# A change to a kernel

A Trainium2 kernel in Tile. Each change is traced through the code before it is run; then its result is given, and at the end why.

## The inputs

From the reference program:

~~~python
D_MODEL = 2048
BATCH = 1
SEQ = 256
DEPTH = 2
EPS = 1e-6
D_A = D_MODEL // 2
CONV_WIDTH = 31
D_B = D_MODEL // 2
CHUNK = 128
HEAD_DIM_B = 128
N_HEADS_B = D_B // HEAD_DIM_B
D_IN_AB = 2 * D_A + 2 * D_B
POOL_WINDOWS = (2, 4, 8, 16)
N_POOL_GROUPS = len(POOL_WINDOWS)
D_POOL_GROUP = D_MODEL // N_POOL_GROUPS
D_FF = -(-8 * D_MODEL // (3 * 256)) * 256
N_MOD = 6
N_EVEN = (DEPTH + 1) // 2
N_ODD = DEPTH // 2
kernel_name = "hybrid_conv_gmlp_pool_adaln_trunk"
_first_inputs = setup_inputs
_narrow_inputs = setup_inputs
~~~

The reference program's inputs, by name, type and shape:

~~~text
x: float32 [1, 256, 2048]
c: float32 [1, 2048]
ada_w: float32 [2, 2048, 12288]
ada_b: float32 [2, 12288]
norm_mix_g: float32 [2, 2048]
norm_ffn_g: float32 [2, 2048]
ab_w_in: float32 [1, 2048, 4096]
a_conv_w: float32 [1, 31, 1024]
a_conv_b: float32 [1, 1024]
a_norm_g: float32 [1, 1024]
a_norm_b: float32 [1, 1024]
b_norm_g: float32 [1, 1024]
b_norm_b: float32 [1, 1024]
b_w_s: float32 [1, 8, 128, 128]
b_bias: float32 [1, 8, 128]
ab_w_out: float32 [1, 2048, 2048]
pool_w: float32 [1, 4, 512, 512]
pool_scale: float32 [1, 2048]
ffn_w1: float32 [2, 2048, 5632]
ffn_w3: float32 [2, 2048, 5632]
ffn_w2: float32 [2, 5632, 2048]
final_g: float32 [2048]
~~~

## The kernel

This version passes the check below. Parts that the changes do not touch are left out, as marked.

~~~python
from contextlib import ExitStack
import concourse.bass as bass
import concourse.tile as tile
from concourse import mybir
from concourse.masks import make_identity
from concourse._compat import with_exitstack
F32 = mybir.dt.float32
F32R = mybir.dt.float32r
AF = mybir.ActivationFunctionType
ALU = mybir.AluOpType
PSUM = bass.MemoryType.PSUM
P = 128
D = 2048
KT = D // P
T = 256
NB = T // P
DFF = 5632
DH = D // 2
HT = DH // P
CW = 31
# ... lines 21 to 26 stand in the diff
    def __init__(self, ctx, tc, ins, out):
        self.ctx, self.tc, self.nc = ctx, tc, tc.nc
        self.i, self.out = ins, out
        self.bg = []
        self.credit = 0.0
        self.late = []
        def pool(name, bufs, **kw):
            return ctx.enter_context(tc.tile_pool(name=name, bufs=bufs, **kw))
# ... lines 35 to 43 stand in the diff
        self.mmp = pool("mmp", 4, space=PSUM)
        self.tpp = pool("tpp", 2, space=PSUM)
        self.adap = pool("adap", 1, space=PSUM)
        self.msp = pool("msp", 1, space=PSUM)
    def consts(self):
        nc, c = self.nc, self.cpool
# ... lines 50 to 52 left out
        rows = {}
# ... lines 54 to 64 left out
        put("a_b", i["a_norm_b"].rearrange("l (k p) -> (l k) p", p=P), HT)
        put("b_bias", i["b_bias"].rearrange("l h t -> (l h) t"), HT)
        self.x = []
        for b in range(NB):
            xb = self.xpool.tile([P, D], F32, name=f"x{b}")
            nc.sync.dma_start(out=xb, in_=i["x"][0, b * P : (b + 1) * P, :])
            self.x.append(xb)
        self.ident = c.tile([P, P], F32, name="ident")
# ... lines 73 to 99 stand in the diff
        return t
    def split(self, raw, h):
        nc = self.nc
        hi = self.hip.tile([P, 2, 512], F32R, name="hi", tag="hi")
        lo = self.lop.tile([P, 2, 512], F32R, name="lo", tag="lo")
        part = raw[:, 2 * h : 2 * h + 2, :]
# ... lines 106 to 132 stand in the diff
        self.tick()
    def banks(self):
        return [self.mmp.tile([P, 512], F32, name=f"mm{b}", tag="mm") for b in range(NB)]
    def tick(self):
        self.credit += self.rate
        while self.credit >= 1.0 and self.bg:
            self.credit -= 1.0
            self.step()
        if not self.bg:
            self.credit = 0.0
    def step(self):
        try:
            next(self.bg[0])
        except StopIteration:
            self.bg.pop(0)
            if self.bg:
                self.step()
    def finish(self, gens):
        while any(g in self.bg for g in gens):
            self.step()
        self.credit = 0.0
    def add(self, *gens):
        self.bg.extend(gens)
# ... lines 156 to 237 stand in the diff
    def rstd(self, b):
        nc = self.nc
        s = self.wk.tile([P, 1], F32, name="s", tag=f"s{b}")
        nc.vector.tensor_reduce(s, self.ss[b], axis=mybir.AxisListType.X, op=ALU.add)
        m = self.wk.tile([P, 1], F32, name="m", tag=f"m{b}")
        nc.vector.tensor_scalar(m, s, 1.0 / D, EPS, op0=ALU.mult, op1=ALU.add)
        r = self.wk.tile([P, 1], F32, name="r", tag=f"r{b}")
        nc.gpsimd.tensor_tensor(r, m, self.mhalf, op=ALU.pow)
# ... lines 246 to 252 stand in the diff
            nc.tensor.transpose(ps[:, a, :], xr[:, P * a : P * a + P], self.ident)
        return ps
    def act_tiles(self, b, q):
        hi = self.apool.tile([P, 4, P], F32R, name=f"ah{b}{q}")
        lo = self.apool.tile([P, 4, P], F32R, name=f"al{b}{q}")
        return hi, lo
# ... lines 259 to 281 stand in the diff
        for a in range(4):
            nc.tensor.transpose(ps[:, a, :], src[:, P * a : P * a + P], self.ident)
        nc.scalar.copy(hi, ps)
# ... lines 285 to 291 stand in the diff
        if squares:
            self.sumsq(b, q)
    def mixer_ab(self):
        nc, i = self.nc, self.i
        with ExitStack() as s:
# ... lines 297 to 305 stand in the diff
            bg, bb = bgb[:, :DH], bgb[:, DH:]
            raw = self.rawp.tile([P, 4, 512], F32, name="raw", tag="raw")
            ws = raw[:, :2, :].rearrange("p a (h s) -> p (a h) s", s=P)
            nc.sync.dma_start(out=ws, in_=i["b_w_s"][0].rearrange("h t s -> t h s"))
            cwr = raw[:, 2:, :].rearrange("p a n -> p (a n)")
            nc.sync.dma_start(out=cwr[:CW, :], in_=i["a_conv_w"][0])
            nc.gpsimd.affine_select(
                out=ws, in_=ws, compare_op=ALU.is_ge, fill=0.0, base=0,
                pattern=[[0, HT], [-1, P]], channel_multiplier=1,
            )
            for hh in range(2):
                ps = self.tpp.tile([P, 4, P], F32, name="tp", tag="tp")
                for a in range(4):
                    nc.tensor.transpose(ps[:, a, :], ws[:, 4 * hh + a, :], self.ident)
                nc.vector.tensor_copy(wcT[:, 4 * hh : 4 * hh + 4, :], ps)
                ps = self.tpp.tile([P, 4, P], F32, name="tp", tag="tp")
                for a in range(4):
                    k = 4 * hh + a
                    nc.tensor.transpose(ps[:, a, :CW], cwr[:CW, k * P : k * P + P], self.ident[:CW, :CW])
# ... lines 325 to 353 stand in the diff
                            src = aT[:, k, j : j + T]
                            if j == 0:
                                nc.vector.tensor_scalar(
                                    co[:, k, :], src, cw[:, k, 0:1], self.col("conv_b", k),
                                    op0=ALU.mult, op1=ALU.add,
                                )
                            else:
                                nc.vector.scalar_tensor_tensor(
# ... lines 362 to 375 stand in the diff
                    nc.scalar.copy(v[b][:, 512 * q : 512 * q + 512], pv[b])
            for b in range(NB):
                st = self.wk.tile([P, 2, nc.vector.BN_STATS_DIM], F32, name="st", tag="st")
                for q in range(2):
                    nc.vector.bn_stats(out=st[:, q, :], in_=v[b][:, 512 * q : 512 * q + 512])
                mv = self.wk.tile([P, nc.vector.BN_AGGR_DIM], F32, name="mv", tag="mv")
                nc.vector.bn_aggr(out=mv, in_=st)
# ... lines 383 to 390 left out
                    ps = self.tpp.tile([P, 4, P], F32, name="tp", tag="tp")
# ... lines 392 to 400 left out
            mixT = [[None] * NB for _ in range(4)]
            for q in range(2):
                pu = proj(D + 512 * q)
                for b in range(NB):
                    bo = self.wk.tile([P, 512], F32, name="bo", tag="hm")
                    nc.vector.tensor_tensor(bo, v[b][:, 512 * q : 512 * q + 512], pu[b], op=ALU.mult)
                    mixT[2 + q][b] = self.mix_tiles(b, 2 + q)
                    self.late.append(lambda bo=bo, t=mixT[2 + q][b]: self.to_act(bo, *t))
            w_out = i["ab_w_out"][0]
# ... lines 410 to 424 stand in the diff
            mean = p.tile([P, T], F32, name="mean")
            nc.scalar.mul(mean, ms, 1.0 / DH)
            sq = p.tile([P, HT, T], F32, name="sq", tag="v")
# ... lines 428 to 440 stand in the diff
                )
            for q in range(2):
                for b in range(NB):
                    hi, lo = self.mix_tiles(b, q)
                    self.split_act(co[:, 4 * q : 4 * q + 4, b * P : (b + 1) * P], hi, lo)
                    mixT[q][b] = (hi, lo)
            out_half(0)
    def mix_tiles(self, b, q):
# ... lines 449 to 580 stand in the diff
def trunk_kernel(ctx: ExitStack, tc: tile.TileContext, ins, out):
    Trunk(ctx, tc, ins, out).run()
_INS = [
    "x", "c", "ada_w", "ada_b", "norm_mix_g", "norm_ffn_g", "ab_w_in", "a_conv_w", "a_conv_b",
    "a_norm_g", "a_norm_b", "b_norm_g", "b_norm_b", "b_w_s", "b_bias", "ab_w_out", "pool_w",
    "pool_scale", "ffn_w1", "ffn_w3", "ffn_w2", "final_g",
# ... lines 587 to 606 left out
~~~

## The check

Each version is built for the chip and then run in the instruction-level simulator with its race detector on. The run must end, and the outputs must be finite and agree with the reference within bounds. A version can fail by a data race, a semaphore race, a deadlock, NaN or inf, wrong values, a read of memory that it has not written, or a refusal by the build. The simulator fills memory that was never written with NaN and refuses most reads of bytes that still belong to an earlier tile. Tile gives a tile its slot at its first write; tiles of one tag take their slots in the order in which the code first writes them, while other ready work may be reordered; a deadlock over slots is found when the kernel is built.

## Change 1, to the kernel above

~~~diff
--- before.py
+++ after.py
@@ -21,6 +21,8 @@
 PADA = CW - 1
 PADC = 16
 EPS = 1e-6
+RAW, HL = 5, 4
+RATES = 1.0, 0.75, 0.5
 WINDOWS = (2, 4, 8, 16)
 SH1, SC1, G1, SH2, SC2, G2 = range(6)
 class Trunk:
@@ -35,9 +37,9 @@
         self.cpool = pool("const", 1)
         self.xpool = pool("resid", 1)
         self.apool = pool("act", 1)
-        self.rawp = pool("raw", 5)
-        self.hip = pool("whi", 3)
-        self.lop = pool("wlo", 3)
+        self.rawp = pool("raw", RAW)
+        self.hip = pool("whi", HL)
+        self.lop = pool("wlo", HL)
         self.accp = pool("acc", 1)
         self.gp = pool("gate", 2)
         self.wk = pool("work", 2)
@@ -73,27 +75,51 @@
         make_identity(nc, self.ident)
         self.ones = c.tile([P, P], F32, name="ones")
         nc.vector.memset(self.ones, 1.0)
-        self.sel = c.tile([P, 4, P], F32, name="sel")
-        nc.gpsimd.memset(self.sel, 0.0)
-        for j in range(4):
-            nc.gpsimd.memset(self.sel[32 * j : 32 * j + 1, j, :], 1.0)
         self.mhalf = c.tile([P, 1], F32, name="mhalf")
         nc.gpsimd.memset(self.mhalf, -0.5)
-        self.inv = c.tile([P, PADC], F32, name="inv")
-        for t in range(PADC):
-            nc.gpsimd.memset(self.inv[:, t : t + 1], 1.0 / (t + 1))
+        self.pick = c.tile([P, 1], F32, name="pick")
+        nc.gpsimd.memset(self.pick, 0.0)
+        for j in range(4):
+            nc.gpsimd.memset(self.pick[32 * j : 32 * j + 1, :], 1.0)
         ps = self.msp.tile([P, 512], F32, name="ps_c", tag="ms")
         nc.tensor.transpose(ps[:, :P], stage, self.ident)
         cols = c.tile([P, P], F32, name="cols")
         nc.vector.tensor_copy(cols, ps[:, :P])
         self.col = lambda name, k: cols[:, rows[name] + k : rows[name] + k + 1]
         self.cols = lambda name, k, n: cols[:, rows[name] + k : rows[name] + k + n]
+        self.adab = c.tile([P, 2, 6 * KT], F32, name="adab")
+        for l in range(2):
+            st = self.wk.tile([P, P], F32, name="st_b", tag="t", bufs=3)
+            nc.scalar.dma_start(out=st[: 6 * KT, :], in_=i["ada_b"][l].rearrange("(k p) -> k p", p=P))
+            ps = self.msp.tile([P, 512], F32, name="ps_b", tag="ms")
+            nc.tensor.transpose(ps[:, : 6 * KT], st[: 6 * KT, :], self.ident[: 6 * KT, : 6 * KT])
+            nc.vector.tensor_copy(self.adab[:, l, :], ps[:, : 6 * KT])
         self.cond = c.tile([P, KT], F32, name="cond")
         nc.scalar.activation(self.cond, self.cols("c", 0, KT), AF.Silu)
-        self.condb = c.tile([P, KT, 32], F32, name="condb")
-        nc.vector.tensor_copy(self.condb, self.cond.unsqueeze(2).to_broadcast([P, KT, 32]))
+    def bands(self, tiles):
+        nc = self.nc
+        self.band = {}
+        for w, t in zip(WINDOWS, tiles):
+            nc.gpsimd.memset(t[:, :3, :], 1.0 / w)
+            for n in range(w - 1):
+                nc.gpsimd.memset(t[:, 0, n : n + 1], 1.0 / (n + 1))
+            for part, off in ((0, 0), (1, P), (2, 0)):
+                nc.gpsimd.affine_select(
+                    out=t[:, part, :], in_=t[:, part, :], compare_op=ALU.is_ge, fill=0.0,
+                    base=w - 1 - off, pattern=[[-1, P]], channel_multiplier=1,
+                )
+                if part != 1:
+                    nc.gpsimd.affine_select(
+                        out=t[:, part, :], in_=t[:, part, :], compare_op=ALU.is_ge, fill=0.0,
+                        base=0, pattern=[[1, P]], channel_multiplier=-1,
+                    )
+                    nc.gpsimd.tensor_tensor(t[:, part, :], t[:, part, :], self.ident, op=ALU.subtract)
+            self.band[w] = t
+            ps = self.msp.tile([P, P], F32, name="ps_bs", tag="ms")
+            nc.tensor.matmul(ps, self.ones, t[:, 0, :], start=True, stop=True)
+            nc.vector.tensor_copy(t[:, 3, :], ps)
     def load_rows(self, src):
-        t = self.wk.tile([P, 512], F32, name="brow", tag="brow")
+        t = self.wk.tile([P, 512], F32, name="brow", tag="brow", bufs=1)
         self.nc.gpsimd.memset(t, 0.0)
         n = src.shape[0] // 512
         self.nc.sync.dma_start(out=t[0 : 32 * n : 32, :], in_=src.rearrange("(j n) -> j n", n=512))
@@ -106,27 +132,57 @@
         nc.scalar.copy(hi, part)
         nc.vector.tensor_tensor(lo, part, hi.bitcast(F32), op=ALU.subtract)
         return hi, lo
-    def unit(self, w, row0, col0, act, ps, first, last):
-        nc = self.nc
+    def load(self, w, row0, col0):
         raw = self.rawp.tile([P, 4, 512], F32, name="raw", tag="raw")
-        nc.sync.dma_start(
+        self.nc.sync.dma_start(
             out=raw,
             in_=w[row0 : row0 + 512, col0 : col0 + 512].rearrange("(k p) n -> p k n", p=P),
         )
+        return raw
+    def unit(self, w, row0, col0, act, ps, first, last):
+        raw = self.load(w, row0, col0)
         for h in range(2):
             hi, lo = self.split(raw, h)
-            for k in range(2):
-                kk = 2 * h + k
-                for b in range(NB):
-                    ah, al = act[b]
-                    nc.tensor.matmul(ps[b], ah[:, kk, :], hi[:, k, :], start=first and kk == 0, stop=False)
-                    nc.tensor.matmul(ps[b], al[:, kk, :], hi[:, k, :], start=False, stop=False)
-            for k in range(2):
-                kk = 2 * h + k
-                for b in range(NB):
-                    nc.tensor.matmul(
-                        ps[b], act[b][0][:, kk, :], lo[:, k, :], start=False, stop=last and kk == 3
-                    )
+            for b in range(NB):
+                self.products(hi, lo, h, act, b, ps, first)
+            for b in range(NB):
+                self.products_lo(hi, lo, h, act, b, ps, last)
+        self.after_unit()
+    def products(self, hi, lo, h, act, b, ps, first):
+        nc = self.nc
+        for k in range(2):
+            kk = 2 * h + k
+            nc.tensor.matmul(ps[b], act[b][0][:, kk, :], hi[:, k, :], start=first and kk == 0, stop=False)
+            nc.tensor.matmul(ps[b], act[b][1][:, kk, :], hi[:, k, :], start=False, stop=False)
+    def products_lo(self, hi, lo, h, act, b, ps, last):
+        for k in range(2):
+            kk = 2 * h + k
+            self.nc.tensor.matmul(
+                ps[b], act[b][0][:, kk, :], lo[:, k, :], start=False, stop=last and kk == 3
+            )
+    def pair(self, w, cells, ps, first, last):
+        parts = []
+        for row0, col0, act in cells:
+            raw = self.load(w, row0, col0)
+            parts.append([self.split(raw, h) for h in range(2)])
+        for b in range(NB):
+            for u, (_, _, act) in enumerate(cells):
+                for h in range(2):
+                    hi, lo = parts[u][h]
+                    self.products(hi, lo, h, act, b, ps, first and u == 0)
+                    self.products_lo(hi, lo, h, act, b, ps, last and u == 1)
+        self.after_unit()
+        self.tick()
+    def chain(self, w, cells, ps, head=False, tail=False):
+        n, u = len(cells), 0
+        while u < n:
+            if (head and u == 0) or (tail and u == n - 2):
+                self.pair(w, cells[u : u + 2], ps, u == 0, u + 2 == n)
+                u += 2
+            else:
+                self.unit(w, *cells[u], ps, u == 0, u + 1 == n)
+                u += 1
+    def after_unit(self):
         late, self.late = self.late, []
         for f in late:
             f()
@@ -156,82 +212,149 @@
         return gens
     def mod(self, l, v, on_pe, then):
         nc = self.nc
-        br = self.load_rows(self.i["ada_b"][l, v * D : (v + 1) * D])
+        w = self.i["ada_w"][l]
         if on_pe:
             ps = self.adap.tile([P, 512], F32, name="ps_ada", tag="ada")
-        else:
-            acc = self.accp.tile([P, D], F32, name="acc", tag="acc")
-        for k in range(KT):
-            raw = self.rawp.tile([P, 4, 512], F32, name="raw", tag="raw")
-            flat = raw.rearrange("p a n -> p (a n)")
-            nc.sync.dma_start(
-                out=flat, in_=self.i["ada_w"][l, k * P : (k + 1) * P, v * D : (v + 1) * D]
-            )
-            if on_pe:
+            for k in range(KT):
+                raw = self.rawp.tile([P, 4, 512], F32, name="raw", tag="raw")
+                nc.sync.dma_start(
+                    out=raw.rearrange("p a n -> p (a n)"), in_=w[k * P : (k + 1) * P, v * D : (v + 1) * D]
+                )
                 for j in range(4):
                     nc.tensor.matmul(
-                        ps[32 * j : 32 * j + 32, :], self.condb[:, k, :], raw[:, j, :],
-                        start=k == 0, stop=k == KT - 1, skip_group_check=True,
-                    )
-            elif k == 0:
-                nc.vector.tensor_scalar(acc, flat, self.cond[:, 0:1], None, op0=ALU.mult)
-            else:
-                nc.vector.scalar_tensor_tensor(
-                    acc, flat, self.cond[:, k : k + 1], acc, op0=ALU.mult, op1=ALU.add
-                )
-            if k < KT - 1:
-                yield
-        if not on_pe:
-            ps = self.adap.tile([P, 512], F32, name="ps_ada", tag="ada")
-            for j in range(4):
-                nc.tensor.matmul(
-                    ps[32 * j : 32 * j + 32, :], self.ones[:, :32], acc[:, 512 * j : 512 * j + 512],
-                    start=True, stop=True, skip_group_check=True,
-                )
+                        ps[32 * j : 32 * j + 32, :], self.cond[:, k : k + 1].to_broadcast([P, 32]),
+                        raw[:, j, :], start=k == 0, stop=k == KT - 1, skip_group_check=True,
+                    )
+                if k < KT - 1:
+                    yield
+        else:
+            ps = None
+            for hh in range(2):
+                acc = self.accp.tile([P, DH], F32, name="acc", tag="acc")
+                for _ in self.weighed(acc, l, v * D + DH * hh):
+                    yield
+                if ps is None:
+                    ps = self.adap.tile([P, 512], F32, name="ps_ada", tag="ada")
+                for j in range(2):
+                    o = 32 * (2 * hh + j)
+                    nc.tensor.matmul(
+                        ps[o : o + 32, :], self.ones[:, :32], acc[:, 512 * j : 512 * j + 512],
+                        start=True, stop=True, skip_group_check=True,
+                    )
+                if hh == 0:
+                    yield
         rows = self.wk.tile([P, 512], F32, name="rows", tag="rows", bufs=1)
-        nc.vector.tensor_tensor(rows, ps, br, op=ALU.add)
+        nc.vector.tensor_tensor(
+            rows, ps, self.load_rows(self.i["ada_b"][l, v * D : (v + 1) * D]), op=ALU.add
+        )
         then(rows)
         yield
-    def to_cols(self, rows, dst):
-        nc = self.nc
-        ps = self.msp.tile([P, 4, P], F32, name="ps_col", tag="ms")
-        for a in range(4):
-            nc.tensor.transpose(ps[:, a, :], rows[:, P * a : P * a + P], self.ident)
-        nc.vector.tensor_copy(
-            dst.rearrange("p (j a) -> p j a", a=4), ps[:, :, 0:P:32].rearrange("p a j -> p j a")
-        )
+    def weighed(self, acc, l, col0):
+        nc = self.nc
+        for u in range(KT // 2):
+            raw = self.rawp.tile([P, 4, 512], F32, name="raw", tag="raw")
+            r2 = raw.rearrange("p (k a) n -> p k (a n)", k=2)
+            nc.sync.dma_start(
+                out=r2,
+                in_=self.i["ada_w"][l, 2 * u * P : 2 * (u + 1) * P, col0 : col0 + DH].rearrange(
+                    "(k p) n -> p k n", p=P
+                ),
+            )
+            for j in range(2):
+                k = 2 * u + j
+                if k == 0:
+                    nc.vector.tensor_scalar(acc, r2[:, j, :], self.cond[:, 0:1], None, op0=ALU.mult)
+                else:
+                    nc.vector.scalar_tensor_tensor(
+                        acc, r2[:, j, :], self.cond[:, k : k + 1], acc, op0=ALU.mult, op1=ALU.add
+                    )
+            if u < KT // 2 - 1:
+                yield
+    def mod_full(self, l, v, dst, gname=None):
+        for hh in range(2):
+            acc = self.accp.tile([P, DH], F32, name="acc", tag="acc")
+            for _ in self.weighed(acc, l, v * D + DH * hh):
+                yield
+            self.put_cols([(acc, self.ones[:, :1])], HT, l, v, HT * hh, dst, gname)
+            yield
+    def mod_cols(self, l, v, q, on_pe, dst, gname=None):
+        nc = self.nc
+        if on_pe:
+            acc = self.adap.tile([P, 512], F32, name="ps_ada", tag="ada")
+        else:
+            acc = self.accp.tile([P, 2, 512], F32, name="accq", tag="acc")
+        for u in range(4):
+            raw = self.load(self.i["ada_w"][l], 512 * u, v * D + 512 * q)
+            for j in range(4):
+                k = 4 * u + j
+                if on_pe:
+                    nc.tensor.matmul(
+                        acc[32 * j : 32 * j + 32, :], self.cond[:, k : k + 1].to_broadcast([P, 32]), raw[:, j, :],
+                        start=u == 0, stop=u == 3, skip_group_check=True,
+                    )
+                elif k < 2:
+                    nc.vector.tensor_scalar(
+                        acc[:, k, :], raw[:, j, :], self.cond[:, k : k + 1], None, op0=ALU.mult
+                    )
+                else:
+                    nc.vector.scalar_tensor_tensor(
+                        acc[:, k % 2, :], raw[:, j, :], self.cond[:, k : k + 1], acc[:, k % 2, :],
+                        op0=ALU.mult, op1=ALU.add,
+                    )
+            if u < 3:
+                yield
+        if on_pe:
+            rows = self.wk.tile([P, 512], F32, name="rows", tag="rows", bufs=1)
+            nc.scalar.copy(rows, acc)
+            parts = [(rows, self.pick)]
+        else:
+            parts = [(acc[:, n, :], self.ones[:, :1]) for n in range(2)]
+        self.put_cols(parts, 4, l, v, 4 * q, dst, gname)
+        yield
+    def put_cols(self, parts, n, l, v, k0, dst, gname):
+        nc = self.nc
+        ps = self.msp.tile([P, 512], F32, name="ps_col", tag="ms")
+        for a in range(n):
+            for u, (src, one) in enumerate(parts):
+                nc.tensor.matmul(
+                    ps[:, a : a + 1], src[:, P * a : P * a + P], one,
+                    start=u == 0, stop=u == len(parts) - 1,
+                )
+        bias = self.adab[:, l, v * KT + k0 : v * KT + k0 + n]
+        if gname is None:
+            nc.vector.tensor_tensor(dst[:, k0 : k0 + n], ps[:, :n], bias, op=ALU.add)
+        else:
+            t = self.wk.tile([P, KT], F32, name="sc", tag="sc")
+            nc.vector.tensor_tensor(t[:, :n], ps[:, :n], bias, op=ALU.add)
+            nc.vector.scalar_tensor_tensor(
+                dst[:, k0 : k0 + n], t[:, :n], 1.0, self.cols(gname, l * KT + k0, n),
+                op0=ALU.add, op1=ALU.mult,
+            )
     def to_bcast(self, rows, dst, n=4):
         nc = self.nc
         for j in range(n):
             ps = self.msp.tile([P, 512], F32, name="ps_bc", tag="ms")
-            nc.tensor.matmul(ps, self.sel[:, j, :], rows, start=True, stop=True)
+            nc.tensor.matmul(ps, self.ident[:, 32 * j : 32 * j + 1].to_broadcast([P, P]), rows, start=True, stop=True)
             nc.scalar.copy(dst[:, 512 * j : 512 * j + 512], ps)
-    def shift(self, l, v, on_pe=False):
-        col = self.cpool.tile([P, KT], F32, name=f"sh{l}{v}")
-        setattr(self, f"sh{l}{v}", col)
-        return self.mod(l, v, on_pe, lambda rows: self.to_cols(rows, col))
-    def scale(self, l, v, gname, on_pe=False):
-        col = self.cpool.tile([P, KT], F32, name=f"gs{l}{v}")
-        setattr(self, f"gs{l}{v}", col)
+    def norm_cols(self, l, sc, sh, gname, sc_pe, sh_pe):
+        self.gs = self.cpool.tile([P, KT], F32, name=f"gs{l}{sc}")
+        self.sh = self.cpool.tile([P, KT], F32, name=f"sh{l}{sh}")
+        self.parts = [
+            self.add(
+                self.mod_cols(l, sc, q, sc_pe, self.gs, gname), self.mod_cols(l, sh, q, sh_pe, self.sh)
+            )
+            for q in range(4)
+        ]
+    def bcast(self, l, v, on_pe, dst, times=None):
         def then(rows):
-            t = self.wk.tile([P, KT], F32, name="sc", tag="sc")
-            self.to_cols(rows, t)
-            self.nc.vector.scalar_tensor_tensor(
-                col, t, 1.0, self.cols(gname, l * KT, KT), op0=ALU.add, op1=ALU.mult
-            )
-        return self.mod(l, v, on_pe, then)
-    def gate(self, l, v, on_pe=False, times=None):
-        def then(rows):
-            g = self.gp.tile([P, D], F32, name="gate", tag="gate")
-            setattr(self, f"g{l}{v}", g)
             if times is not None:
                 self.nc.vector.tensor_tensor(rows, rows, self.load_rows(times), op=ALU.mult)
-            self.to_bcast(rows, g)
+            self.to_bcast(rows, dst)
         return self.mod(l, v, on_pe, then)
     def sumsq(self, b, q):
         if q == 0:
             self.ss[b] = self.wk.tile([P, 4], F32, name="ss", tag=f"ss{b}")
-        junk = self.wk.tile([P, 512], F32, name="junk", tag="junk", bufs=1)
+        junk = self.wk.tile([P, 512], mybir.dt.bfloat16, name="junk", tag="junk", bufs=1)
         self.nc.scalar.activation(
             junk, self.x[b][:, 512 * q : 512 * q + 512], AF.Square, accum_out=self.ss[b][:, q : q + 1]
         )
@@ -246,7 +369,7 @@
         return r
     def transposed(self, b, q, r):
         nc = self.nc
-        xr = self.wk.tile([P, 512], F32, name="xr", tag="xr")
+        xr = self.wk.tile([P, 512], F32, name="xr", tag="t", bufs=3)
         nc.vector.tensor_scalar(xr, self.x[b][:, 512 * q : 512 * q + 512], r, None, op0=ALU.mult)
         ps = self.tpp.tile([P, 4, P], F32, name="tp", tag="tp")
         for a in range(4):
@@ -259,23 +382,40 @@
     def split_act(self, src, hi, lo):
         self.nc.scalar.copy(hi, src)
         self.nc.vector.tensor_tensor(lo, src, hi.bitcast(F32), op=ALU.subtract)
+    def scaled(self, src, q, b, gs, sh):
+        nc = self.nc
+        h = self.wk.tile([P, 4, P], F32, name="h32", tag="h32")
+        for a in range(4):
+            k = 4 * q + a
+            nc.scalar.activation(
+                h[:, a, :], src[:, a, :], AF.Identity, scale=gs[:, k : k + 1], bias=sh[:, k : k + 1]
+            )
+        hi, lo = self.act_tiles(b, q)
+        self.split_act(h, hi, lo)
+        return hi, lo
     def normed(self, gs, sh):
-        nc = self.nc
-        r = [self.rstd(b) for b in range(NB)]
         act = [[None] * NB for _ in range(4)]
+        for b in range(NB):
+            r = self.rstd(b)
+            for q in range(4):
+                act[q][b] = self.scaled(self.transposed(b, q, r), q, b, gs, sh)
+        return act
+    def started(self, w_cols, xT, rate):
+        for b in range(NB):
+            r = self.rstd(b)
+            for q in range(4):
+                self.nc.scalar.copy(xT[b][q], self.transposed(b, q, r))
+        self.rate = 0.0
+        ps = [self.banks(), self.banks()]
+        ps.append([self.tpp.tile([P, 512], F32, name=f"mt{b}", tag="tp") for b in range(NB)])
+        act = []
         for q in range(4):
-            for b in range(NB):
-                ps = self.transposed(b, q, r[b])
-                h = self.wk.tile([P, 4, P], F32, name="h32", tag="h32")
-                for a in range(4):
-                    k = 4 * q + a
-                    nc.scalar.activation(
-                        h[:, a, :], ps[:, a, :], AF.Identity, scale=gs[:, k : k + 1], bias=sh[:, k : k + 1]
-                    )
-                hi, lo = self.act_tiles(b, q)
-                self.split_act(h, hi, lo)
-                act[q][b] = (hi, lo)
-        return act
+            self.finish(self.parts[q])
+            act.append([self.scaled(xT[b][q], q, b, self.gs, self.sh) for b in range(NB)])
+            for u, (w, col0) in enumerate(w_cols):
+                self.unit(w, 512 * q, col0, act[q], ps[u], q == 0, q == 3)
+        self.rate = rate
+        return act, ps
     def to_act(self, src, hi, lo):
         nc = self.nc
         ps = self.tpp.tile([P, 4, P], F32, name="tp", tag="tp")
@@ -285,7 +425,7 @@
         nc.vector.tensor_tensor(lo, ps, hi.bitcast(F32), op=ALU.subtract)
     def residual(self, ps, g, q, b, squares):
         nc = self.nc
-        t = self.wk.tile([P, 512], F32, name="gy", tag="gy")
+        t = self.wk.tile([P, 512], F32, name="gy", tag="t", bufs=3)
         xs = self.x[b][:, 512 * q : 512 * q + 512]
         nc.vector.tensor_tensor(t, ps, g[:, 512 * q : 512 * q + 512], op=ALU.mult)
         nc.vector.tensor_tensor(xs, xs, t, op=ALU.add)
@@ -297,9 +437,6 @@
             p = s.enter_context(self.tc.tile_pool(name="ab", bufs=1))
             aT = p.tile([P, HT, PADA + T], F32, name="aT")
             nc.gpsimd.memset(aT[:, :, :PADA], 0.0)
-            co = p.tile([P, HT, T], F32, name="co")
-            vv = p.tile([P, NB, DH], F32, name="vv", tag="v")
-            v = [vv[:, b, :] for b in range(NB)]
             wcT = p.tile([P, HT, P], F32, name="wcT")
             cw = p.tile([P, HT, 32], F32, name="cw")
             bgb = self.gp.tile([P, D], F32, name="bgb", tag="gate")
@@ -325,29 +462,37 @@
                 nc.vector.tensor_copy(cw[:, 4 * hh : 4 * hh + 4, :CW], ps[:, :, :CW])
             self.to_bcast(self.load_rows(i["b_norm_g"][0]), bg, 2)
             self.to_bcast(self.load_rows(i["b_norm_b"][0]), bb, 2)
-            act = self.normed(self.gs01, self.sh00)
             w_in = i["ab_w_in"][0]
+            xT = [
+                p.tile([P, KT, P], F32, name=f"xT{b}", tag="co" if b else "v").rearrange("p (q a) t -> p q a t", a=4)
+                for b in range(NB)
+            ]
+            act, held = self.started(
+                [(w_in, 0), (w_in, DH), (w_in, 512)], [[xT[b][:, q] for q in range(4)] for b in range(NB)],
+                RATES[0],
+            )
+            co = p.tile([P, HT, T], F32, name="co", tag="co")
+            vv = p.tile([P, NB, DH], F32, name="vv", tag="v")
+            v = [vv[:, b, :] for b in range(NB)]
             def proj(col0):
                 ps = self.banks()
-                for q in range(4):
-                    self.unit(w_in, 512 * q, col0, act[q], ps, q == 0, q == 3)
+                self.chain(w_in, [(512 * q, col0, act[q]) for q in range(4)], ps)
                 return ps
-            for q in range(2):
-                pv = proj(512 * q)
-                pg = proj(DH + 512 * q)
+            def gated(q, pv, pg):
                 for b in range(NB):
                     sg = self.wk.tile([P, 512], F32, name="sg", tag="s1")
                     nc.scalar.activation(sg, pg[b], AF.Sigmoid)
                     at = self.wk.tile([P, 512], F32, name="at", tag="hm")
                     nc.vector.tensor_tensor(at, sg, pv[b], op=ALU.mult)
                     def post(at=at, q=q, b=b):
-                        ps = self.tpp.tile([P, 4, P], F32, name="tp", tag="tp")
+                        ps = self.msp.tile([P, 4, P], F32, name="tp", tag="ms")
                         for a in range(4):
                             nc.tensor.transpose(ps[:, a, :], at[:, P * a : P * a + P], self.ident)
                         nc.scalar.copy(aT[:, 4 * q : 4 * q + 4, PADA + b * P : PADA + (b + 1) * P], ps)
                     self.late.append(post)
+            gated(0, held[0], held[1])
+            gated(1, held[2], proj(DH + 512))
             def conv():
-                n = 0
                 for t0 in range(0, HT, 2):
                     for j in range(CW):
                         for k in (t0, t0 + 1):
@@ -362,14 +507,6 @@
                                     co[:, k, :], src, cw[:, k, j : j + 1], co[:, k, :],
                                     op0=ALU.mult, op1=ALU.add,
                                 )
-                            n += 1
-                            if n % 12 == 0:
-                                yield
-            self.conv = conv()
-            def taps(n=1):
-                for _ in range(n):
-                    next(self.conv, None)
-            self.hook = taps
             for q in range(2):
                 pv = proj(D + DH + 512 * q)
                 for b in range(NB):
@@ -410,15 +547,15 @@
             def out_half(half):
                 for n in range(4):
                     ps = self.banks()
-                    for q in (2 * half, 2 * half + 1):
-                        self.unit(w_out, 512 * q, 512 * n, mixT[q], ps, q == 2 * half, q == 2 * half + 1)
+                    self.chain(
+                        w_out, [(512 * q, 512 * n, mixT[q]) for q in (2 * half, 2 * half + 1)], ps,
+                        tail=half == 0 and n == 3,
+                    )
                     for b in range(NB):
-                        self.residual(ps[b], self.g02, n, b, half == 0)
-            self.finish([self.gen_g1])
+                        self.residual(ps[b], self.g1, n, b, half == 0)
+            self.finish(self.gen_g1)
             out_half(1)
-            for _ in self.conv:
-                pass
-            self.hook = None
+            conv()
             ms = self.msp.tile([P, T], F32, name="ps_ln", tag="ms")
             for k in range(HT):
                 nc.tensor.matmul(ms, self.ones, co[:, k, :], start=k == 0, stop=k == HT - 1)
@@ -428,13 +565,22 @@
             nc.vector.tensor_tensor(co, co, mean.unsqueeze(1).to_broadcast([P, HT, T]), op=ALU.subtract)
             for k in range(HT):
                 nc.scalar.activation(sq[:, k, :], co[:, k, :], AF.Square)
-            ms = self.msp.tile([P, T], F32, name="ps_ln", tag="ms")
-            for k in range(HT):
-                nc.tensor.matmul(ms, self.ones, sq[:, k, :], start=k == 0, stop=k == HT - 1)
-            rv = p.tile([P, T], F32, name="rv")
+            ms = self.msp.tile([P, NB], F32, name="ps_var", tag="ms")
+            for b in range(NB):
+                for k in range(HT):
+                    nc.tensor.matmul(
+                        ms[:, b : b + 1], sq[:, k, b * P : (b + 1) * P], self.ones[:, :1],
+                        start=k == 0, stop=k == HT - 1,
+                    )
+            rv = p.tile([P, NB], F32, name="rv")
             nc.vector.tensor_scalar(rv, ms, 1.0 / DH, EPS, op0=ALU.mult, op1=ALU.add)
-            nc.gpsimd.tensor_tensor(rv, rv, self.mhalf.to_broadcast([P, T]), op=ALU.pow)
-            nc.vector.tensor_tensor(co, co, rv.unsqueeze(1).to_broadcast([P, HT, T]), op=ALU.mult)
+            nc.gpsimd.tensor_tensor(rv, rv, self.mhalf.to_broadcast([P, NB]), op=ALU.pow)
+            rw = p.tile([P, NB, P], F32, name="rw")
+            nc.vector.tensor_copy(rw, rv.unsqueeze(2).to_broadcast([P, NB, P]))
+            ms = self.msp.tile([P, T], F32, name="ps_rstd", tag="ms")
+            for b in range(NB):
+                nc.tensor.matmul(ms[:, b * P : (b + 1) * P], rw[:, b, :], self.ident, start=True, stop=True)
+            nc.vector.tensor_tensor(co, co, ms.unsqueeze(1).to_broadcast([P, HT, T]), op=ALU.mult)
             for k in range(HT):
                 nc.scalar.activation(
                     co[:, k, :], co[:, k, :], AF.Silu, scale=self.col("a_g", k), bias=self.col("a_b", k)
@@ -449,132 +595,164 @@
         hi = self.apool.tile([P, 4, P], F32R, name=f"mh{b}{q}", tag=f"ah{b}{q}")
         lo = self.apool.tile([P, 4, P], F32R, name=f"ml{b}{q}", tag=f"al{b}{q}")
         return hi, lo
-    def mixer_c(self):
-        nc = self.nc
-        gs, sh = self.gs11, self.sh10
-        r = [self.rstd(b) for b in range(NB)]
-        with ExitStack() as s:
-            p = s.enter_context(self.tc.tile_pool(name="mc", bufs=2))
-            for g in range(4):
-                w = WINDOWS[g]
-                h = p.tile([P, 4, PADC + T], F32, name="hc", tag="hc")
-                nc.gpsimd.memset(h[:, :, :PADC], 0.0)
-                for b in range(NB):
-                    ps = self.transposed(b, g, r[b])
-                    for a in range(4):
-                        k = 4 * g + a
+    def mixer_c(self, gs, sh):
+        nc = self.nc
+        r = [None] * NB
+        for g in range(4):
+            w = WINDOWS[g]
+            fs = slice(512 * g, 512 * g + 512)
+            band = self.band[w]
+            h, act = [], []
+            shs = self.wk.tile([P, KT], F32, name="shs", tag="shs")
+            nc.vector.tensor_scalar(shs, sh, band[:, 3, P - 1 : P], None, op0=ALU.mult)
+            for b in range(NB):
+                if r[b] is None:
+                    r[b] = self.rstd(b)
+                t = self.wk.tile([P, 512], F32, name="xc", tag="xc", bufs=2)
+                nc.vector.tensor_scalar(t, self.x[b][:, fs], r[b], None, op0=ALU.mult)
+                h.append(t)
+                ps = self.tpp.tile([P, 4, P], F32, name="tp", tag="tp")
+                pl = self.wk.tile([P, 4, P], F32, name="h32", tag="h32")
+                for a in range(4):
+                    k = 4 * g + a
+                    for s in range(b + 1):
+                        nc.tensor.matmul(
+                            ps[:, a, :], h[s][:, P * a : P * a + P],
+                            band[:, 0 if b == 0 else 1 + s, :], start=s == 0, stop=s == b,
+                        )
+                    if b == 0:
+                        nc.scalar.activation(pl[:, a, :], ps[:, a, :], AF.Copy, scale=gs[:, k : k + 1])
+                        nc.vector.scalar_tensor_tensor(
+                            pl[:, a, :], band[:, 3, :], sh[:, k : k + 1], pl[:, a, :],
+                            op0=ALU.mult, op1=ALU.add,
+                        )
+                    else:
                         nc.scalar.activation(
-                            h[:, a, PADC + b * P : PADC + (b + 1) * P], ps[:, a, :], AF.Identity,
-                            scale=gs[:, k : k + 1], bias=sh[:, k : k + 1],
+                            pl[:, a, :], ps[:, a, :], AF.Identity,
+                            scale=gs[:, k : k + 1], bias=shs[:, k : k + 1],
                         )
-                cur, step = h, 1
-                while step < w:
-                    nxt = p.tile([P, 4, PADC + T], F32, name="sum", tag="sum")
-                    lo = 2 * step - 1
-                    nc.vector.tensor_tensor(
-                        nxt[:, :, lo:], cur[:, :, lo:], cur[:, :, lo - step : PADC + T - step], op=ALU.add
-                    )
-                    cur, step = nxt, 2 * step
-                pl = p.tile([P, 4, T], F32, name="pl", tag="pl")
-                head = p.tile([P, 4, PADC], F32, name="head", tag="head")
-                nc.vector.tensor_tensor(
-                    head[:, :, : w - 1], cur[:, :, PADC : PADC + w - 1],
-                    self.inv[:, : w - 1].unsqueeze(1).to_broadcast([P, 4, w - 1]), op=ALU.mult,
-                )
-                nc.vector.tensor_tensor(
-                    pl[:, :, : w - 1], head[:, :, : w - 1], h[:, :, PADC : PADC + w - 1], op=ALU.subtract
-                )
-                nc.vector.scalar_tensor_tensor(
-                    pl[:, :, w - 1 :], cur[:, :, PADC + w - 1 :], 1.0 / w, h[:, :, PADC + w - 1 :],
-                    op0=ALU.mult, op1=ALU.subtract,
-                )
-                act = []
-                for b in range(NB):
-                    hi, lo = self.mix_tiles(b, g)
-                    self.split_act(pl[:, :, b * P : (b + 1) * P], hi, lo)
-                    act.append((hi, lo))
-                ps = self.banks()
-                self.unit(self.i["pool_w"][0, g], 0, 0, act, ps, True, True)
-                for b in range(NB):
-                    self.residual(ps[b], self.g12, g, b, True)
-    def ffn(self, l, gen_g2):
+                hi, lo = self.mix_tiles(b, g)
+                self.split_act(pl, hi, lo)
+                act.append((hi, lo))
+            ps = self.banks()
+            self.unit(self.i["pool_w"][0, g], 0, 0, act, ps, True, True)
+            for b in range(NB):
+                self.residual(ps[b], self.g1, g, b, True)
+    def ffn(self, p, l, started, gen_g2):
         nc, i = self.nc, self.i
         w1, w3, w2 = i["ffn_w1"][l], i["ffn_w3"][l], i["ffn_w2"][l]
-        act = self.normed(getattr(self, f"gs{l}{SC2}"), getattr(self, f"sh{l}{SH2}"))
-        with ExitStack() as s:
-            p = s.enter_context(self.tc.tile_pool(name=f"ffn{l}", bufs=1))
-            nch = DFF // 512
-            groups = [range(a, min(a + 4, nch)) for a in range(0, nch, 4)]
-            for gi, grp in enumerate(groups):
-                hid = []
-                for ci, n in enumerate(grp):
-                    p1 = self.banks()
-                    for q in range(4):
-                        self.unit(w1, 512 * q, 512 * n, act[q], p1, q == 0, q == 3)
-                    s1 = []
-                    for b in range(NB):
-                        t = self.wk.tile([P, 512], F32, name="s1", tag="s1")
-                        nc.scalar.activation(t, p1[b], AF.Silu)
-                        s1.append(t)
-                    p3 = self.banks()
-                    for q in range(4):
-                        self.unit(w3, 512 * q, 512 * n, act[q], p3, q == 0, q == 3)
-                    pair = []
-                    for b in range(NB):
-                        hm = self.wk.tile([P, 512], F32, name="hm", tag="hm")
-                        nc.vector.tensor_tensor(hm, s1[b], p3[b], op=ALU.mult)
-                        hi = p.tile([P, 4, P], F32R, name=f"hh{b}{ci}")
-                        lo = p.tile([P, 4, P], F32R, name=f"hl{b}{ci}")
-                        pair.append((hi, lo))
-                        self.late.append(lambda hm=hm, hi=hi, lo=lo: self.to_act(hm, hi, lo))
-                    hid.append(pair)
-                if gi == 0:
-                    self.finish(gen_g2)
-                gate = getattr(self, f"g{l}{G2}")
-                for n in range(4):
-                    ps = self.banks()
-                    for ci, m in enumerate(grp):
-                        self.unit(w2, 512 * m, 512 * n, hid[ci], ps, ci == 0, ci == len(grp) - 1)
-                    for b in range(NB):
-                        self.residual(ps[b], gate, n, b, gi == len(groups) - 1)
+        nch = DFF // 512
+        groups = [range(a, min(a + 4, nch)) for a in range(0, nch, 4)]
+        held = {}
+        if started:
+            xT = [
+                [p.tile([P, 4, P], F32, name=f"xT{b}{q}", tag=f"hh{b}{q}") for q in range(4)]
+                for b in range(NB)
+            ]
+            act, ps = self.started([(w1, 0), (w3, 0), (w1, 512)], xT, RATES[1])
+            held = {(1, 0): ps[0], (3, 0): ps[1], (1, 1): ps[2]}
+        else:
+            act = self.normed(self.gs, self.sh)
+        def up(which, n):
+            if (which, n) in held:
+                return held.pop((which, n))
+            ps = self.banks()
+            self.chain(
+                w1 if which == 1 else w3, [(512 * q, 512 * n, act[q]) for q in range(4)], ps,
+                head=which == 1 and n == 0,
+            )
+            return ps
+        posts = []
+        for gi, grp in enumerate(groups):
+            hid = []
+            for ci, n in enumerate(grp):
+                p1 = up(1, n)
+                if n == 1:
+                    self.late = posts + self.late
+                    posts = []
+                s1 = []
+                for b in range(NB):
+                    t = self.wk.tile([P, 512], F32, name="s1", tag="s1")
+                    nc.scalar.activation(t, p1[b], AF.Silu)
+                    s1.append(t)
+                p3 = up(3, n)
+                pair = []
+                for b in range(NB):
+                    hm = self.wk.tile([P, 512], F32, name="hm", tag="hm")
+                    nc.vector.tensor_tensor(hm, s1[b], p3[b], op=ALU.mult)
+                    hi = p.tile([P, 4, P], F32R, name=f"hh{b}{ci}", tag=f"hh{b}{ci}")
+                    lo = p.tile([P, 4, P], F32R, name=f"hl{b}{ci}", tag=f"hl{b}{ci}")
+                    pair.append((hi, lo))
+                    self.late.append(lambda hm=hm, hi=hi, lo=lo: self.to_act(hm, hi, lo))
+                hid.append(pair)
+                if held:
+                    posts, self.late = self.late, []
+            if gi == 0:
+                self.finish(gen_g2)
+            elif gi == 2 and l == 0:
+                spare = "hh03", "hh13", "hl03", "hl13"
+                self.bands([p.tile([P, 4, P], F32, name=f"band{t}", tag=t) for t in spare])
+            for n in range(4):
+                ps = self.banks()
+                last = gi == len(groups) - 1
+                self.chain(
+                    w2, [(512 * m, 512 * n, hid[ci]) for ci, m in enumerate(grp)], ps,
+                    tail=last and n == 3,
+                )
+                for b in range(NB):
+                    self.residual(ps[b], self.g2, n, b, last)
+                    if last and l == 1:
+                        xs = self.x[b][:, 512 * n : 512 * n + 512]
+                        nc.vector.tensor_tensor(xs, xs, self.fg[:, 512 * n : 512 * n + 512], op=ALU.mult)
+    def gate(self):
+        return self.gp.tile([P, D], F32, name="gate", tag="gate")
     def run(self):
-        nc = self.nc
+        nc, i = self.nc, self.i
         self.ss = [None] * NB
-        self.hook = None
-        self.rate = 0.0
         self.consts()
         for b in range(NB):
             for q in range(4):
                 self.sumsq(b, q)
-        self.finish(self.add(self.scale(0, SC1, "mix_g", True), self.shift(0, SH1, True)))
-        (self.gen_g1,) = self.add(self.gate(0, G1, True))
-        pre = self.add(self.scale(0, SC2, "ffn_g"), self.shift(0, SH2))
-        self.rate = 1.0
+        self.norm_cols(0, SC1, SH1, "mix_g", True, False)
+        mix_cols = (self.gs, self.sh, self.parts)
+        self.g1 = self.gate()
+        self.gen_g1 = self.add(self.bcast(0, G1, True, self.g1))
+        self.norm_cols(0, SC2, SH2, "ffn_g", True, True)
+        ffn_cols = (self.gs, self.sh, self.parts)
+        self.gs, self.sh, self.parts = mix_cols
         self.mixer_ab()
-        self.finish(pre)
-        g2 = self.add(self.gate(0, G2))
-        nxt = self.add(
-            self.scale(1, SC1, "mix_g"), self.shift(1, SH1),
-            self.gate(1, G1, times=self.i["pool_scale"][0]),
-            self.scale(1, SC2, "ffn_g"), self.shift(1, SH2),
-        )
-        self.rate = 0.75
-        self.ffn(0, g2)
-        self.finish(nxt)
-        self.rate = 0.0
-        self.mixer_c()
-        g2 = self.add(self.gate(1, G2))
-        self.rate = 0.5
-        self.ffn(1, g2)
-        fg = self.gp.tile([P, D], F32, name="fg", tag="gate")
-        self.to_bcast(self.load_rows(self.i["final_g"]), fg)
+        self.gs, self.sh, self.parts = ffn_cols
+        self.g2 = self.gate()
+        g2 = self.add(self.bcast(0, G2, False, self.g2))
+        def cols(name):
+            return self.cpool.tile([P, KT], F32, name=name)
+        gs11, sh10, gs14, sh13 = cols("gs11"), cols("sh10"), cols("gs14"), cols("sh13")
+        with ExitStack() as s:
+            p = s.enter_context(self.tc.tile_pool(name="ffn", bufs=1))
+            self.g1 = self.gate()
+            nxt = self.add(
+                self.mod_full(1, SC1, gs11, "mix_g"), self.mod_full(1, SH1, sh10),
+                self.bcast(1, G1, False, self.g1, times=i["pool_scale"][0]),
+                self.mod_full(1, SC2, gs14, "ffn_g"), self.mod_full(1, SH2, sh13),
+            )
+            self.ffn(p, 0, True, g2)
+            self.finish(nxt)
+            self.rate = 0.0
+            self.mixer_c(gs11, sh10)
+            self.gs, self.sh = gs14, sh13
+            self.g2 = self.gate()
+            g2 = self.add(self.bcast(1, G2, False, self.g2))
+            self.fg = self.gate()
+            self.to_bcast(self.load_rows(i["final_g"]), self.fg)
+            self.rate = RATES[2]
+            self.ffn(p, 1, False, g2)
         for b in range(NB):
             r = self.rstd(b)
-            for q in range(4):
-                o = self.wk.tile([P, 512], F32, name="o", tag="xr")
-                sl = slice(512 * q, 512 * q + 512)
-                nc.vector.scalar_tensor_tensor(o, self.x[b][:, sl], r, fg[:, sl], op0=ALU.mult, op1=ALU.mult)
-                (nc.sync if q % 2 == 0 else nc.scalar).dma_start(
+            for q in range(2):
+                sl = slice(DH * q, DH * q + DH)
+                o = self.x[b][:, sl]
+                nc.vector.tensor_scalar(o, o, r, None, op0=ALU.mult)
+                (nc.sync if q == 0 else nc.scalar).dma_start(
                     out=self.out[0, b * P : (b + 1) * P, sl], in_=o
                 )
 @with_exitstack
~~~

### Trace

1. Hunks in order.
- `RAW, HL = 5, 4`: `whi` and `wlo` grow from 3 to 4 slots of 4096 B.
- `consts`: `sel`, `inv`, `condb` go; `pick` [128,1] and `adab` [128,2,96] come, through tags "t" and "ms".
- `bands`: four [128,4,128] tiles on spare ffn tags; `brow` drops to one slot.
- `unit`, `pair`, `chain`: matmul order and flags on "mm" banks.
- `mod`, `weighed`, `mod_full`, `mod_cols`, `put_cols`, `to_bcast`: step-0 stationary operands, "acc" halved, one-column outputs on "ms".
- `junk` becomes bf16; `xr`, `gy` share "t" (3 slots).
- `started`: three bank pairs held, the third on both "tp" slots.
- `mixer_ab`: `xT` on tags "v"/"co", `post` on "ms", `conv` without yields, new variance path.
- `mixer_c`: pooling by matmul.
- `ffn`, `run`: held banks, gate order, `fg` folded in, output in place.

2. Flags. In `pair`, bank b gets `start` only at u=0, h=0, k=0 and `stop` at u=1, kk=3. It holds four `hi` and four `lo` at once, which equals HL=4. With 3 cells and `tail`: u=0 is a `unit`, u=1 a `pair` with last true. With 2 cells: one `pair`, first and last. In `put_cols`, column a=0 takes its parts (start, then stop) before a=1 starts. The Trainium skill, "PSUM — Partial Sum Buffer", states that a first matmul clears the written-bits of bank × quadrant but not the data, so finished columns survive. The same covers `ps_var`, `ps_rstd` and `ps[:, a, :]` in `mixer_c`. In `mod_cols`, `start=u == 0` hits quadrants j=0..3 separately.

3. Modulation values. `mod_cols` on PE: quadrant j sums k=4u+j; `pick` is 1 at partitions 0, 32, 64, 96, so the product adds the four partial sums. All 128 partitions of `rows` are written by the copy. The DVE form starts `acc[:, 0]` and `acc[:, 1]` at k=0, 1 and sums both against `ones`. `ada_b[l]` has 12288 = 96×128 values; `st[:96]` is written and only `st[:96]` is read. The last bias slice taken, v=4, ends at 80. `mod` off PE writes quadrants 0, 32 (hh=0) and 64, 96 (hh=1) before `rows` reads `ps`. `i` in `consts` is already used by `put`.

4. Does `started` deadlock on "tp"? All eight `transposed` tiles are copied to `xT` before `mt0`, `mt1` are first written. While they are held, background work uses only "ada", "ms", "acc", "raw", "rows", "brow", "sc". In the mixer, `gated(0, …)` frees four "mm" banks; `proj(DH + 512)` then runs, and its late `post` takes "ms". `gated(1, …)` frees "tp". The two "hm" tiles of q=0 are read by the posts after the first unit of that `proj`, before q=1 writes the next two. In `ffn` 0: n=0 pops two held entries, `held` is still non-empty, so the `to_act` calls are parked in `posts`. At n=1 the Silu reads `mt0/mt1`, and the parked calls run after the first unit of `up(3, 1)`. The cycle is cut by `posts, self.late = self.late, []`.

5. Gate slots (2). First writes in code order: `bgb`, g1(0), g2(0), g1(1), `fg`, g2(1). g2(0) is queued after `mixer_ab`, when `bgb` has no reader left; g1(1) follows g1(0), last read in `out_half(0)`. `fg` and g2(1) are written after `mixer_c`, when g2(0) and g1(1) are done. Never more than two live. `self.g1` is rebound only after `mixer_ab` returns.

6. Shared single slots. `xT0`, `vv`, `sq` follow each other on "v" (8192 B each); `xT1` and `co` on "co". `xT` is last read at q=3 of `started`. Bands are written at gi=2, whose group 8..10 uses ci 0..2 only; "hh03" etc. were last read in gi=1 and are next written at ci=3 of `ffn` 1, after `mixer_c`. `brow`: each tile is read once before the next `load_rows`. `self.rate` is set in `started` before the first `tick`. `conv` has no `yield` left, so `conv()` runs its body where the drain loop stood.

7. Band arithmetic, w=4, row s, column n. Part 0 keeps 3+s−n ≥ 0 and n−s ≥ 0, with 1, 1/2, 1/3 in columns 0..2 and 1/4 after, minus identity. Part 1 keeps 3−128+s−n ≥ 0: n=0 takes s=125..127, the tail of the earlier block. b=0 uses part 0; b=1 uses part 1 with `h[0]` and part 2 with `h[1]`, two "xc" slots. Part 3 is the column sum, about 0, matching mean(shift) − shift. `r[0]`, `r[1]` are both formed in g=0 before `residual` replaces `self.ss`. The old formula is reproduced.

8. Variance and output. `ms[:, b]` is per-token; `rw[t, b, m] = rv[t, b]` against `ident` gives out[m, n] = rv[n, b]. The last multiply has one PSUM input, which VectorE allows. In `ffn` 1, `sumsq` reads `x` before the `fg` multiply overwrites it; Tile tracks that edge. The result is x·fg·r. `junk` is bf16, but `accum_out` stays fp32.

9. SBUF per partition, bytes. x 16384, act 32768, raw 40960, hi+lo 32768, acc 4096, gate 16384: 143360. Work: t 6144, brow 2048, rows 2048, junk 1024, h32 4096, s1 4096, hm 4096, xc 4096: 27648, small tags about 960. Constants about 3456. ffn pool 32768 (ab about 32736). Total about 208192 against the roughly 212992 usable given by the Trainium skill, "SBUF — State Buffer". Against the old version: +8192 −4096 −4096 +800 −1024, a net fall of about 200 B. Tiles in the omitted lines are unchanged. It fits. PSUM stays at 4+2+1+1 banks.

10. New operand forms. `self.cond[:, k : k + 1].to_broadcast([P, 32])` and the `ident` broadcast are stationary operands with partition step unchanged and column step 0; every byte read is written in `consts`. The Trainium skill does not say whether the build takes a step-0 fp32 stationary operand, a one-column fp32 matmul output, or `AF.Copy` with a pointer scale. The one-column outputs are 4-byte aligned fp32 inside one bank. These stay open as possible refusals, not as shown faults. GpSimd in `bands` touches SBUF only.

11. Weighing. No certain fault was found in slots, flags, values or space. The riskiest new access is the hold of both "tp" slots through `started`, closed by moving `post` to "ms" and by the `if held:` parking. The remaining risk is a refusal of the operands of step 10, then a slot cycle through omitted lines. The version is expected to pass.

Verdict before the run: it passes the check (chance of passing: 69 in 100).

### Result

The version passed the check.

## Why change 1 passed

A near version deadlocked:

~~~text
DeadlockException: Deadlock detected!
Tile at_1241 (needed by I-1242, InstTensorTensor from kernel.py::486) is waiting for a slot of tag 'hm' of pool 'work' (bufs=2); all of that tag's slots are held by at_1071, at_1075.
Tile tp_1283 (needed by I-1284, InstMatmult from kernel.py::490) is waiting for a slot of tag 'tp' (without tag= or offset=, a tile's tag is its name) of pool 'tpp' (bufs=2); all of that tag's slots are held by mt0_298, mt1_299.
Tile brow_7259 (needed by I-7260, InstMemset from kernel.py::123) is waiting for a slot of tag 'brow' (without tag= or offset=, a tile's tag is its name) of pool 'work' (bufs=1); all of that tag's slots are held by brow_4653.
[cut]
~~~

From that version to this one:

~~~diff
--- before.py
+++ after.py
@@ -486,5 +486,5 @@
                     nc.vector.tensor_tensor(at, sg, pv[b], op=ALU.mult)
                     def post(at=at, q=q, b=b):
-                        ps = self.tpp.tile([P, 4, P], F32, name="tp", tag="tp")
+                        ps = self.msp.tile([P, 4, P], F32, name="tp", tag="ms")
                         for a in range(4):
                             nc.tensor.transpose(ps[:, a, :], at[:, P * a : P * a + P], self.ident)
@@ -492,8 +492,5 @@
                     self.late.append(post)
             gated(0, held[0], held[1])
-            posts, self.late = self.late, []
-            pg = proj(DH + 512)
-            gated(1, held[2], pg)
-            self.late = posts + self.late
+            gated(1, held[2], proj(DH + 512))
             def conv():
                 for t0 in range(0, HT, 2):
~~~

The riskiest place is `started`, which keeps its third accumulator pair, `mt0` and `mt1`, in both slots of tag "tp". In `mixer_ab` they stay live until `gated(1, …)` reads `held[2]`.

The deciding rule comes from the check: tiles of one tag are first written in code order, and a write needs a free slot.

In the near version, `post` took its `ps` from "tp", and the q=0 posts were parked behind `gated(1, held[2], pg)`. The message gives the cycle:
- `at_1241` waits for an "hm" slot, both held by `at_1071` and `at_1075`, the two `at` tiles of q=0.
- Their readers are the transposes in `post`, and `tp_1283` waits for "tp", held by `mt0_298` and `mt1_299`.
- Those are freed only by the multiply that writes the q=1 `at` tiles.

The `brow` wait is likely a consequence. Tile found this while building, so no program existed.

Here `ps = self.msp.tile([P, 4, P], F32, name="tp", tag="ms")` cuts the cycle. The posts run after the first unit of `proj(DH + 512)` and free "hm" without needing "tp". The kernel before the change also put `post` on "tp", but it held no accumulator on "tp". `ffn` can keep its `to_act` posts on "tp", because `nc.scalar.activation(t, p1[b], AF.Silu)` frees `mt0`/`mt1` through tag "s1", not "hm".

The trace in hindsight. Step 4 decided it: it followed the hold on both "tp" slots and named the move of `post` to "ms", the line the near version lacked. Its last sentence is false, and so is step 11's credit to the `if held:` parking: `up(1, 1)` only pops a held pair, so no `after_unit` runs between `posts, self.late = self.late, []` and `self.late = posts + self.late`, and the parking changes nothing. `ffn` is safe because the Silu that reads `mt0`/`mt1` comes before the first unit of `up(3, 1)` and needs only "s1". Step 6's "read once" is also wrong: `to_bcast` reads a `brow` tile two or four times, though all of these reads come before the next `load_rows`.

Step 9 rested on estimates for small tags and constants and on omitted lines. Step 5's "`bgb` has no reader left" rested partly on omitted lines.

The pass settles step 10 for the build and simulator: step-0 stationary operands, one-column fp32 matmul outputs and `AF.Copy` with a pointer scale were accepted. It also settles the space total and a slot cycle through omitted lines. These forms on a chip: not run.

To carry over. When a change holds every slot of a PSUM tag across later code, list each other tile of that tag, deferred callbacks included, and check that the instruction freeing the held tiles does not need a slot that only those callbacks release.
